# A change to a kernel

A Trainium2 kernel in raw Bass. Each change is traced through the code before it is run; then its result is given, and at the end why.

## The inputs

From the reference program:

~~~python
D_MODEL = 1024
BATCH = 1
SEQ = 256
DEPTH = 1
PLE_DIM = 256
CHUNK = 128
A_GROUPS = 8
A_GROUP_DIM = D_MODEL // A_GROUPS
A_WIDTH = A_GROUPS * A_GROUP_DIM
B_HEADS = 8
B_QK_DIM = 64
B_V_DIM = 2 * B_QK_DIM
B_QK_WIDTH = B_HEADS * 2 * B_QK_DIM
B_WIDTH = B_HEADS * B_V_DIM
Q_BLOCK = 128
ROPE_THETA = 10000.0
LN_EPS = 1e-5
RMS_EPS = 1e-5
DEEPNORM_ALPHA = (2 * DEPTH) ** 0.25
DEEPNORM_BETA = (8 * DEPTH) ** -0.25
IN_SIZES = (A_WIDTH, A_WIDTH, A_WIDTH, B_QK_WIDTH, B_QK_WIDTH, B_WIDTH, B_WIDTH, D_MODEL, D_MODEL)
IN_WIDTH = sum(IN_SIZES)
IN_OFFSETS = tuple(int(o) for o in np.cumsum(IN_SIZES)[:-1])
B_V_OFFSET = 3 * A_WIDTH + 2 * B_QK_WIDTH
MLA_HEADS = 8
MLA_Q_LORA = 256
MLA_KV_LORA = 128
MLA_NOPE = 64
MLA_ROPE = 32
MLA_V = 64
MLA_QK = MLA_NOPE + MLA_ROPE
MLA_WIDTH = MLA_HEADS * MLA_V
FOX_HEADS = 8
FOX_HEAD_DIM = 64
FOX_WIDTH = FOX_HEADS * FOX_HEAD_DIM
IN_COLS = MLA_Q_LORA + MLA_KV_LORA + MLA_ROPE + 3 * FOX_WIDTH + FOX_HEADS + 2 * D_MODEL
def setup_inputs(seed=0):
    out = dict(first_inputs(seed))
    for name, value in second_inputs(seed + 1).items():
        if name != "x":
            out[name + "_2"] = value
    return out
def setup_inputs(seed=0):
    import zlib
    import numpy as np
    out = dict(_drawn_inputs(seed))
    spreads = {}
    factors = {'a_ln_g': 5.131,
     'a_ln_b': 5.83,
     'a_b_s': 2.785,
     'b_lam_k1': 8.0,
     'b_lam_q2': 8.0,
     'b_subln_g': 6.486,
     'g_mix_norm_2': 3.579,
     'g_q_lat_2': 8.0,
     'g_kv_lat_2': 6.692,
     'g_final_2': 7.84,
     'g_ffn_norm_2': 2.908}
    for name, (base, spread) in spreads.items():
        noise = np.random.default_rng([zlib.crc32(name.encode()), seed]).standard_normal(out[name].shape)
        drawn = base * np.exp(spread * noise) if base else spread * noise
        out[name] = __import__('jax').numpy.asarray(drawn.astype(out[name].dtype))
    for name, factor in factors.items():
        out[name] = (out[name] * factor).astype(out[name].dtype)
    return out
~~~

## The kernel

This version passes the check below. Parts that the changes do not touch are left out, as marked.

~~~python
from contextlib import ExitStack
import concourse.bass as bass
from concourse import mybir
F32 = mybir.dt.float32
I32 = mybir.dt.int32
F32R = mybir.dt.float32r
ALU = mybir.AluOpType
ACT = mybir.ActivationFunctionType
AX = mybir.AxisListType
NS = 6
NH = 3
NE = 16
# ... lines 13 to 18 left out
class Queue:
    def __init__(self, sem):
        self.sem, self.n, self.ops, self.met = sem, 0, [], {}
    def wait(self, *tokens):
        for tok in tokens:
            if tok is None:
                continue
            sem, v = tok
            if self.met.get(id(sem), 0) < v:
                self.met[id(sem)] = v
                self.ops.append(lambda e, s=sem, v=v: e.wait_ge(s, v))
    def do(self, fn, *tokens, sig=True):
        self.wait(*tokens)
        if sig:
            self.n += 1
            self.ops.append(lambda e: fn(e).then_inc(self.sem, 1))
            return (self.sem, self.n)
        self.ops.append(fn)
        return None
    def dma(self, out, in_, sem, *tokens):
        self.wait(*tokens)
        sem[1] += 1
        self.ops.append(lambda e, o=out, i=in_, s=sem[0]: e.dma_start(o, i).then_inc(s, 16))
# ... lines 42 to 45 left out
def two_blocks(nc, D, out):
    ctx = ExitStack()
    with ctx:
# ... lines 49 to 55 left out
        def place(name, shape, dt=F32, at=None):
            n = 4
            for q in shape[1:]:
                n *= q
            off = pos[0] if at is None else at
            if at is None:
                pos[0] += -(-n // 32) * 32
            return nc.alloc_sbuf_tensor_at(name, shape, dt, offset=base + off)
# ... lines 64 to 73 left out
        gsb = place("gsb", [128, 2, 16])
        g8 = place("g8", [128, 16, 8])
        gslot = place("gslot", [128, 8])
        cnt = place("cnt", [128, 1], I32)
        rbuf = place("rbuf", [128, 2, 1024])
        gbuf = place("gbuf", [128, 2, 1024])
        X0 = pos[0]
        ring = place("ring", [128, NS, 2048])
        hl = place("hl", [128, NH, 2, 1024], F32R)
        Lh = [place(f"L{i}", [128, 2, 8, 256], F32R) for i in range(2)]
        X1 = pos[0]
        bs = place("bs", [128, 6, 2048])
        tri = place("tri", [128, 128])
        mneg = place("mneg", [128, 128])
        invf = place("invf", [128, 48])
        posi = place("posi", [128, 4], I32)
        trig = place("trig", [128, 6, 64])
        cs = place("cs", [128, 6, 64])
        identr = place("identr", [128, 128], F32R)
        mnegr = place("mnegr", [128, 256], F32R)
        macc = place("macc", [128, 2, 512])
        mla_o = place("mla_o", [128, 2, 512])
        ex = place("ex", [128, 3, 2, 384])
# ... lines 97 to 103 stand in the diff
        h3hl = place("h3hl", [128, 2, 2, 1024], F32R, at=X1 + 8 * K)
        xe = place("xe", [128, 1024], at=X1 + 24 * K)
        yy = place("yy", [128, 2, 1024], F32R, at=X1 + 28 * K)
        sh_ = place("sh_", [128, 2, 768], at=X1 + 28 * K)
# ... lines 108 to 115 stand in the diff
        junk = place("junk", [128, 2, 1024], at=X1 + 16 * K)
        xs = gbuf[:, 0, :]
        PS = [ctx.enter_context(nc.psum_tensor(f"ps{i}", [128, 512], F32)) for i in range(8)]
        T = Queue(newsem("pe"))
        V = Queue(newsem("dve"))
        A = Queue(newsem("act"))
        G = Queue(newsem("pool"))
        S = Queue(newsem("sp"))
        slot_sem = [[newsem(f"slot{i}"), 0] for i in range(NS)]
        c_sem = [newsem("consts"), 0]
        out_sem = [[newsem("outs0"), 0], [newsem("outs1"), 0]]
        sq_toks, outs_done, comb_last = [None, None], [None, None], [None, None]
        consts = (
            (ident[:, :], D["k_mats"][:, 0]), (tri[:, :], D["k_mats"][:, 1]),
            (stri[:, :], D["k_mats"][:, 2]), (mneg[:, :], D["k_mats"][:, 3]),
            (iota[:, :], D["k_iota"]), (cols[:, :], D["cols"]),
            (brd[:, :], bass.AP(D["small"].tensor, 0, [[0, 128], [1, 456]])),
            (invf[:, :], bass.AP(D["k_invf"].tensor, 0, [[0, 128], [1, 48]])), (posi[:, :], D["pos"]),
        )
        ctok = (c_sem[0], 16 * len(consts))
        onetok = V.do(lambda e: e.memset(ones[:, :], 1.0))
        loads, freed = [], {}
        loads2, freed2 = [], {}
        jobs, names = [], {}
        slot2_sem = [[newsem(f"slotb{i}"), 0] for i in range(NE)]
        def load(*parts):
            i = len(loads)
            loads.append(parts)
            sem = slot_sem[i % NS]
            sem[1] += len(parts)
            return i, (sem[0], 16 * sem[1])
        def slot(i):
            return ring[:, i % NS, :]
        def free(i, *toks):
            freed[i] = toks
        def load2(shape, src):
            i = len(loads2)
            loads2.append((shape, src))
            sem = slot2_sem[i % NE]
# ... lines 155 to 162 stand in the diff
            return w[:, a:b].rearrange("(k p) n -> p k n", p=128)
        banks = {"i": 0, "n": 8}
        bank_free = [()] * 8
        def bank():
            b = banks["i"]
            banks["i"] = (b + 1) % banks["n"]
            T.wait(*bank_free[b])
            bank_free[b] = None
            return b
        def bfree(b, *toks):
            bank_free[b] = toks
        def B(i):
            return rbuf[:, :, :] if i == 0 else bs[:, i - 1, :].rearrange("p (m n) -> p m n", m=2)
        def mm(o, l, r, start, stop, *toks, sig=False):
            return T.do(lambda e: e.matmul(o, l, r, start=start, stop=stop), *toks, sig=sig)
        def tr(o, i, *toks, sig=False, n=128):
            return T.do(lambda e: e.transpose(o, i, ident[0:n, 0:n]), *toks, sig=sig)
        def tt(o, a, b, op, *toks):
            return V.do(lambda e: e.tensor_tensor(o, a, b, op), *toks)
        def tsc(o, a, s1, s2, op0, op1, *toks):
            if s2 is None:
                return V.do(lambda e: e.tensor_scalar(o, a, s1, None, op0), *toks)
            return V.do(lambda e: e.tensor_scalar(o, a, s1, s2, op0, op1), *toks)
# ... lines 186 to 211 left out
        def block_of(name, half, W, a, width, k0, K):
            i, tok = load((0, [K, width], kn(W, a, a + width)[:, k0:k0 + K]))
            v = slot(i)[:, 0:K * width].rearrange("p (k n) -> p k n", k=K)
            add_pieces(name, half, i, tok, v, K, width)
        def add_pieces(name, half, i, tok, v, K, width):
            b = blocks.setdefault(name, [])
            while len(b) <= half:
                b.append([])
            names[i] = name
            for q in range(K // 2):
                b[half].append(len(pieces))
                pieces.append([i, tok, v[:, 2 * q:2 * q + 2, :], width, q == K // 2 - 1, None, None])
# ... lines 224 to 228 left out
        def vec(*names_):
            return load(*[(1024 * j, [1024], bass.AP(D[n].tensor, 0, [[0, 128], [1, 1024]])) for j, n in enumerate(names_)])
        def order(text):
            for n in text.split():
# ... lines 233 to 235 left out
                elif n[0] == "m":
                    c = int(n[1:])
                    mod_loads.append([load((0, [4, 512], kn(D["w_mod"], 512 * c, 512 * c + 512)[:, k0:k0 + 4]))
                                      for k0 in (0, 4)])
                elif n in ("pg0", "pg1", "ba0", "ba1", "bb0", "bb1", "wo0", "wo1", "wp0", "wp1"):
                    W = D[{"pg": "w_ple_gate", "ba": "w_branch_a", "bb": "w_branch_b", "wo": "w_out",
# ... lines 242 to 246 left out
                    other["wsT"] = load((0, [8, 128], D["wsT"]))
                elif n == "ln":
                    other[n] = vec("ln_g", "ln_b")
                elif n == "ple":
                    other["pT"] = load((0, [2, 256], D["pT"]))
                    i, tok = load((0, [2, 1024], kn(D["w_ple"], 0, 1024)))
                    v = slot(i).rearrange("p (k n) -> p k n", k=2)
                    for c in range(2):
                        add_pieces(n, c, i, tok, v[:, :, 512 * c:512 * c + 512], 2, 512)
                    pieces[-2][4] = False
                elif n == "c0":
                    for k0 in (0, 4):
                        i, tok = load((0, "cat", kn(W2_, 0, 416)[:, k0:k0 + 4]),
                                      (416, "cat", kn(W2_, 1952, 1960)[:, k0:k0 + 4]))
                        add_pieces(n, 0, i, tok, slot(i)[:, 0:4 * 424].rearrange("p (k n) -> p k n", k=4), 4, 424)
                elif n == "up":
                    other["qup"] = load((0, [2, 768], kn(D["w_q_up_2"], 0, 768)))
                    other["kvup"] = load((0, [1024], D["w_kv_up_2"]))
                elif n in ("om", "of"):
                    for c in range(2):
                        block_of(n, c, D["w_o_mla_2" if n == "om" else "w_o_fox_2"], 512 * c, 512, 0, 4)
                else:
                    a = {"fq": 416, "fk": 928, "fv": 1440, "g0": 1960, "g1": 2472, "g2": 2984, "g3": 3496}[n]
                    w8(n, W2_, a, a + 512)
# ... lines 271 to 277 stand in the diff
                g = prepared[0]
                prepared[0] += 1
                i, tok, src, width, last, _, _ = p = pieces[g]
                before = pieces[g - NH][6] if g >= NH else None
                while len(mod_boxes) < len(mod_loads) and mod_loads[len(mod_boxes)][0][0] < i:
                    mod_boxes.append(job(mod_steps(len(mod_boxes))))
                while i >= NS and i - NS not in freed:
                    assert jobs, names[i]
                    step_jobs(1)
                hi, lo = (hl[:, g % NH, j, 0:2 * width].rearrange("p (k n) -> p k n", k=2) for j in range(2))
                t1 = acp(hi, src, tok, before)
                if g % POOL == POOL - 1:
                    t2 = G.do(lambda e, lo=lo, src=src, hi=hi: e.tensor_tensor(lo, src, hi.bitcast(F32),
                                                                               ALU.subtract), t1, tok, before)
                else:
                    t2 = tt(lo, src, hi.bitcast(F32), ALU.subtract, t1, tok, before)
                p[5] = (t1, t2)
                p.append((hi, lo))
                step_jobs(STEPS)
                if last:
                    free(i, t1, *[pieces[x][5][1] for x in range(max(0, g - 1), g + 1) if pieces[x][0] == i])
        def job(gen):
            box = {"gen": gen}
            jobs.append(box)
# ... lines 302 to 357 left out
        su = {}
        def set_up():
# ... lines 360 to 375 left out
            mask_tok = [vcp(identr[:, :], ident[:, :], ctok)]
            mask_tok += [vcp(mnegr[:, 128 * i:128 * i + 128], mneg[:, :], ctok) for i in range(2)]
# ... lines 378 to 380 left out
            su.update(nlam=nlam_tok, cond=cond_tok, subg=subg_tok, mask=mask_tok, r1=rope1, r2=rope2)
# ... lines 382 to 384 left out
        def mod_steps(c):
            acc = macc[:, c % 2, :]
            t = None
            for h, (i, tok) in enumerate(mod_loads[c]):
                w = slot(i).rearrange("p (k n) -> p k n", k=4)
                for k in range(4):
                    if h == k == 0:
                        assert len(mod_toks) >= c - 1
                        t = tsc(acc, w[:, 0, :], cond[:, 0:1], None, ALU.mult, None, tok, su["cond"],
                                mod_toks[c - 2] if c > 1 else None)
                    else:
                        t = stt(acc, w[:, k, :], cond[:, 4 * h + k:4 * h + k + 1], acc, ALU.mult, ALU.add, t, tok)
# ... lines 397 to 405 left out
        def mod_pe(box):
            c, acc, t = finish(box)
            kind, half = c // 2, c % 2
            b = bank()
            if kind in (2, 5):
                j = 0 if kind == 2 else 1
                t = mm(PS[b][:, :], ones[:, :], acc, True, True, t, onetok, sig=True)
                mod_toks.append(t)
                o = GATES[:, j, 512 * half:512 * half + 512]
                t = tt(o, PS[b][:, :], o, ALU.add, t, g_tok)
            elif kind in (0, 1):
                for f in range(4):
                    t2 = mm(PS[b][:, f:f + 1], acc[:, 128 * f:128 * f + 128], ones[:, 0:1], True, True, t, onetok,
                            sig=f == 3)
                mod_toks.append(t2)
                o = modcol[:, kind, 4 * half:4 * half + 4]
                t = tt(o, PS[b][:, 0:4], cols[:, 8 + 8 * kind + 4 * half:12 + 8 * kind + 4 * half], ALU.add, t2, ctok)
            else:
                j = kind - 1
                for k in range(8):
                    t2 = mm(PS[b][64 * half:64 * half + 64, k:k + 1],
                            acc.rearrange("p (q k) -> p k q", k=8)[:, k, :], ones[:, 0:1], True, True, t, onetok,
                            sig=k == 7)
                mod_toks.append(t2)
                p = slice(64 * half, 64 * half + 64)
                t = tt(modcol[p, j, :], PS[b][p, 0:8], cols[p, 8 + 8 * j:16 + 8 * j], ALU.add, t2, ctok)
            bfree(b, t)
            mdone.append(t)
        def project(block, c, L, l_toks, width, evac):
            mod_sums()
            bb = [bank(), bank()]
            ps = blocks[block][c]
            for n, g in enumerate(ps):
                ensure(g + 3)
                hi, lo = pieces[g][7]
                for m in range(2):
                    o = PS[bb[m]][:, 0:width]
                    for k in range(2):
                        kk = 2 * n + k
                        xh, xo = (L[:, j, kk, 128 * m:128 * m + 128] for j in range(2))
                        first, last = n == 0 and k == 0, n == len(ps) - 1 and k == 1
                        mm(o, xh, hi[:, k, :], first, False, *pieces[g][5],
                           *(l_toks(m, kk) if callable(l_toks) else l_toks))
                        mm(o, xo, hi[:, k, :], False, False)
                        t = mm(o, xh, lo[:, k, :], False, last, sig=k == 1)
# ... lines 451 to 455 left out
            for m in range(2):
                bfree(bb[m], evac(m, bb[m], bfree_later[m]))
            yield t
        bfree_later = [None, None]
        def project32(lhs, lhs_toks, w, wtok, K, width, evac):
            for m in range(2):
                b = bank()
                for k in range(K):
                    t = mm(PS[b][:, 0:width], lhs[:, k, 128 * m:128 * m + 128], w[:, k, 0:width], k == 0, k == K - 1,
                           wtok, *lhs_toks, sig=k == K - 1)
# ... lines 466 to 472 left out
        def to_features(src, src_toks, dst_fn, nblk, width=128, group=4):
            toks = []
            for j0 in range(0, nblk, group):
                for m in range(2):
                    b = bank()
                    n = min(group, nblk - j0)
                    for j in range(n):
                        t = tr(PS[b][0:width, 128 * j:128 * j + 128], src(m, j0 + j), ctok, *src_toks, sig=j == n - 1)
                    t = dst_fn(m, j0, n, PS[b][0:width, 0:128 * n].rearrange("p (j t) -> p j t", j=n), t)
                    bfree(b, t)
                    toks.append(t)
# ... lines 484 to 488 left out
        def bc_last(ap, n):
            return ap.unsqueeze(len(ap.shape)).to_broadcast(list(ap.shape) + [n])
# ... lines 491 to 545 left out
        def layer_norm(buf, toks, g, b, gtok):
            for m in range(2):
                t = V.do(lambda e, m=m: e.bn_aggr(st[:, 64 + 2 * m:66 + 2 * m], st[:, 160 + 12 * m:172 + 12 * m]),
                         *toks)
            t1 = tsc(st[:, 68:70], st[:, 64:68].rearrange("p (m a) -> p m a", a=2)[:, :, 1], 1e-5, None, ALU.add, None, t)
            t1 = act(st[:, 68:70], st[:, 68:70], ACT.Sqrt, t1)
            for m in range(2):
                t = stt(buf[:, m, :], buf[:, m, :], st[:, 64 + 2 * m:65 + 2 * m], g, ALU.subtract, ALU.mult, t, gtok)
                yield
            t = V.do(lambda e: e.reciprocal(st[:, 70:72], st[:, 68:70]), t1, t)
            outs = []
            for m in range(2):
                outs.append(stt(buf[:, m, :], buf[:, m, :], st[:, 70 + m:71 + m], b, ALU.mult, ALU.add, t, gtok))
                yield
            return outs
        def root(m, t):
            v = st[:, 68 + m:69 + m]
            t = tt(v, st[:, 64 + 2 * m:65 + 2 * m], st[:, 65 + 2 * m:66 + 2 * m], ALU.add, *t)
            t = tsc(v, v, 1.0 / 1024, 1e-6, ALU.mult, ALU.add, t)
            t = act(v, v, ACT.Sqrt, t)
            return V.do(lambda e: e.reciprocal(st[:, 70 + m:71 + m], v), t)
        def square(junk, src, m, c, *toks):
            return act(junk, src, ACT.Square, *toks, accum_out=st[:, 64 + 2 * m + c:65 + 2 * m + c])
# ... lines 569 to 581 stand in the diff
                             ex_free[n % 3])
                if scale != 1.0:
                    for nm in nms:
                        t = tsc(nm, nm, scale, None, ALU.mult, None, t)
                for qt in range(2):
                    W = 128 * (qt + 1)
                    t2 = act(E[:, u, 128 * qt:128 * qt + W], PS[b][:, 128 * qt:128 * qt + W], ACT.Exp, t,
                             ex_free[n % 3], bias=nms[qt], scale=scale,
                             accum_out=st[:, st0 + 2 * qt + u:st0 + 2 * qt + u + 1])
                bfree(b, t2)
                r.append(t2)
            t = V.do(lambda e: e.reciprocal(st[:, st0 + 8:st0 + 12], st[:, st0:st0 + 4]), *r)
            return t
        ex_free = [None] * 3
        att_free = [None] * 2
        def turn(n, src, tok):
            m = len(src)
            ts = []
            for u in range(m):
                b = bank()
                for j in range(3):
                    t = tr(PS[b][:, 128 * j:128 * j + 128], src[u][:, 128 * j:128 * j + 128], tok, ctok, sig=j == 2)
                o = att[:, n % 2, 384 * u:384 * u + 384]
                t2 = cp(o, PS[b][:, 0:384], t, *(att_free[n % 2] or ()))
                bfree(b, t2)
                ts.append(t2)
            ex_free[n % 3] = t
            return ts
        def weigh(n, v, d, evac, *toks):
            m = len(v)
            b = bank()
            for qt in range(2):
                for u in range(m):
                    o = PS[b][:, (qt * m + u) * d:(qt * m + u) * d + d]
                    a = att[:, n % 2, 384 * u:384 * u + 384]
                    for kt in range(qt + 1):
                        j = 0 if qt == 0 else 2 - kt
                        t = mm(o, a[:, 128 * j:128 * j + 128], v[u](kt), kt == 0, kt == qt, *toks,
                               sig=(qt == 1 and u == m - 1 and kt == 1))
            att_free[n % 2] = (t,)
            bfree(b, evac(PS[b][:, 0:2 * m * d], t))
        g_tok = G.dma(gbuf[:, :, :], bass.AP(D["bgate"].tensor, 0, [[0, 128], [1024, 2], [1, 1024]]), [newsem("gb"), 0],
# ... lines 624 to 665 left out
        def rope_all(src, base, *toks):
            r = []
            for m in range(2):
                r.append((yield from rope(hv(ROT, m), hv(src, m), m, 32, 16, base, *toks)))
# ... lines 670 to 672 left out
        job_q = job(rope_all(RAW, 2, su["r1"], *got("q")))
# ... lines 674 to 689 left out
        def head_steps():
            at = {}
            for s in range(10):
                if s < 8:
# ... lines 694 to 699 left out
                    t = tsc(nr, rc.rearrange("p (q u) -> p q u", u=2)[:, :, 1], nlam, None, ALU.mult, None, t, su["nlam"])
                    E = ex[:, h % 3]
                    for qt in range(2):
                        sl = slice(128 * qt, 128 * qt + 128 * (qt + 1))
                        t = tsc(E[:, 0, sl], E[:, 0, sl], rc[:, 2 * qt:2 * qt + 1], None, ALU.mult, None, t)
                        t = stt(E[:, 0, sl], E[:, 1, sl], nr[:, qt:qt + 1], E[:, 0, sl], ALU.mult, ALU.add, t)
                    at[h] = t
                if 1 <= s < 9:
                    h1 = s - 1
                    at[h1] = turn(h1, [ex[:, h1 % 3, 0]], at[h1])
                if s >= 2:
                    h2 = s - 2
                    def ev(ps, t, h2=h2):
                        t = cp(OO[:, :, 128 * h2:128 * h2 + 128], ps.rearrange("p (m d) -> p m d", m=2), t, rope_done)
                        o_toks.append(t)
                        return t
                    weigh(h2, [lambda kt, h2=h2: VV[:, kt, 128 * h2:128 * h2 + 128]], 128, ev, *at[h2], *vt)
# ... lines 717 to 726 left out
        def keep_va(c):
            f = keep("va", VA, 512 * c, None, ACT.Gelu)
            def evac(m, b, t):
                t = f(m, b, t)
                va_s.append(stats(VA[:, m, 512 * c:512 * c + 512], m, c, t))
# ... lines 732 to 750 left out
        for m in range(2):
            for half in range(2):
                b = bank()
                for j in range(4):
                    gI = 4 * half + j
                    t = mm(PS[b][:, 128 * j:128 * j + 128], wsT[:, gI, :], VA[:, m, 128 * gI:128 * gI + 128], True, True,
                           ws_tok, *va_t, sig=j == 3)
# ... lines 758 to 775 left out
        def head_norm():
# ... lines 777 to 779 left out
            for m in range(2):
                c = slice(1024 * m, 1024 * m + 1024)
# ... lines 782 to 790 left out
            for m in range(2):
                o8 = O16[:, 8 * m:8 * m + 8, :]
                c = slice(1024 * m, 1024 * m + 1024)
                t2 = tt(o8, o8, bc_last(st[:, 96 + 8 * m:104 + 8 * m], 128), ALU.mult, t)
                yield
                t2 = tt(o8, o8, subg.unsqueeze(1).to_broadcast([128, 8, 128]), ALU.mult, t2, su["subg"])
                yield
                r.append(tt(oo[:, c], oo[:, c], zz_[:, c], ALU.mult, t2, *got("zb")))
# ... lines 799 to 804 left out
        i, tok = other["pT"]
        pF = slot(i)[:, 0:512].rearrange("p (k t) -> p k t", k=2)
        pL = place("pL", [128, 2, 2, 256], F32R, at=pos_att)
        ptok = split(pL[:, 0], pL[:, 1], pF, tok, att_pe)
# ... lines 809 to 850 left out
        for m in range(2):
# ... lines 852 to 855 left out
            x2.append(stt(R[:, m, :], R[:, m, :], mean(m), lg, ALU.subtract, ALU.mult, t, ltok))
        def affine(m):
            t = V.do(lambda e: e.reciprocal(st[:, 78 + m:79 + m], st[:, 76 + m:77 + m]), t1[m])
            for c in range(2):
                o = R[:, m, 512 * c:512 * c + 512]
                x2[m] = stt(o, o, st[:, 78 + m:79 + m], lb[:, 512 * c:512 * c + 512], ALU.mult, ALU.add, t, x2[m])
                sq.append(square(XN[:, m, 512 * c:512 * c + 512], o, m, c, x2[m], mt_pe))
# ... lines 863 to 869 left out
        for m in range(2):
            t = root(m, [sq[2 * m + 1]])
            xn.append(tsc(XN[:, m, :], R[:, m, :], st[:, 70:71], None, ALU.mult, None, t) if m == 0 else
# ... lines 873 to 914 left out
        for m in range(2):
            lat.append(tsc(PR[:, m, 0:256], PR[:, m, 0:256], st[:, 70 + m:71 + m], None, ALU.mult, None, tkv))
            lat.append(tsc(PR[:, m, 256:384], PR[:, m, 256:384], st[:, 142 + m:143 + m], None, ALU.mult, None, tkv))
# ... lines 918 to 947 left out
        def rope_lat():
            qr, kr = [], []
            for m in range(2):
                v = heads(QU, m, 96)[:, :, 64:96]
                qr.append((yield from rope(v, v, m, 16, 8, 4, lt_pe, su["r2"], *got("qu"))))
                yield
            for m in range(2):
# ... lines 955 to 957 left out
                kr.append(vcp(heads(KM, m, 96)[:, :, 64:96], PR[:, m, 384:416].unsqueeze(1).to_broadcast([128, 8, 32]),
# ... lines 959 to 983 left out
        b = bank()
        mm(PS[b][:, 0:8], tri[:, :], z[:, 0, :], True, True, lf_tok, ctok)
        mm(PS[b][:, 8:16], tri[:, :], z[:, 1, :], True, False)
        t = mm(PS[b][:, 8:16], ones[:, :], z[:, 0, :], False, True, sig=True)
# ... lines 988 to 990 left out
        for m in range(2):
            for buf, nm, acc, one, sg in ((FQ, "fq", 64, 65, 1.0), (FK, "fk", 65, 64, -1.0)):
# ... lines 993 to 995 left out
                (fq if sg > 0 else fk).append(t)
        om, of = [], []
        hold = {"n": 0}
        def pairs(qf, kf, v, toks, scale, sink, dst, *pre):
            at = {}
            for s in range(6):
                if s < 4:
# ... lines 1003 to 1006 left out
                    at[s] = (n, st0, t)
                if 1 <= s < 5:
                    n, st0, t = at[s - 1]
                    ts = turn(n, [ex[:, n % 3, 0], ex[:, n % 3, 1]], t)
                    at[s - 1] = (n, st0, ts)
                if s >= 2:
                    n, st0, ts = at[s - 2]
                    def ev(ps, t, p=s - 2, st0=st0):
# ... lines 1015 to 1018 left out
                        sink.append(t)
                        return t
                    weigh(n, [lambda kt, u=u, p=s - 2: v(2 * p + u, kt) for u in range(2)], 64, ev, *ts)
# ... lines 1022 to 1032 left out
        hs = pairs(lambda h: QM[0:96, h, :], lambda h: KMT[0:96, h, :], lambda h, kt: V2[:, kt, 64 * h:64 * h + 64],
# ... lines 1034 to 1045 left out
        hs = pairs(lambda h: QF[0:66, h, :], lambda h: KF[0:66, h, :], lambda h, kt: FV[:, kt, 64 * h:64 * h + 64],
# ... lines 1047 to 1086 left out
        isd, sdtok = load2([2, 1024], kn(D["w_sh_down_2"], 0, 1024))
        NP = 32
        ld = {}
        for E0 in range(0, 64, 2):
            for E in (E0, E0 + 1):
                ld[("g", E)] = load2([8, 256], D["w_exp_gate_2"][E].rearrange("(p k) n -> p k n", k=8))
                ld[("u", E)] = load2([8, 256], D["w_exp_up_2"][E].rearrange("(p k) n -> p k n", k=8))
            for E in (E0, E0 + 1):
                ld[("d", E)] = load2([2, 1024], kn(D["w_exp_down_2"][E], 0, 1024))
        rk = [root(m, [tk[("r2", m, c)] for c in range(2)]) for m in range(2)]
        xn = []
        for m in range(2):
            o, i_ = xp[:, m, :].rearrange("p (k f) -> p f k", k=8), R[:, m, :].rearrange("p (f k) -> p f k", k=8)
            xn.append(tsc(o, i_, st[:, 70:71], None, ALU.mult, None, rk[0]) if m == 0 else
# ... lines 1101 to 1110 left out
        wr = slot2(ir)[:, 0:512].rearrange("p (k n) -> p k n", k=8)
# ... lines 1112 to 1115 left out
        b = bank()
        for m in range(2):
            for k in range(8):
                t = mm(PS[b][:, 64 * m:64 * m + 64], ht3[:, k, 128 * m:128 * m + 128], wr[:, k, :], k == 0, k == 7,
                       rtok, *h3T, sig=k == 7)
        free2(ir, t)
# ... lines 1122 to 1131 left out
        for bb in range(4, 8):
            T.wait(*bank_free[bb])
        banks["i"], banks["n"] = banks["i"] % 4, 4
        first = [True]
        def acc_mm(m, c, l, r, last, *toks, sig=False):
            return mm(PS[4 + 2 * m + c][:, :], l, r, first[0], last, *toks, sig=sig)
        h3 = got("h3")
        wsg, wsu = (slot2(i).rearrange("p (k n) -> p k n", k=8) for i in (isg, isu))
        wsd = slot2(isd).rearrange("p (k n) -> p k n", k=2)
        sh = []
        def shared_hidden(m):
            b = bank()
            for w, tok, o in ((wsg, sgtok, 0), (wsu, sutok, 256)):
                for k in range(8):
                    t = mm(PS[b][:, o:o + 256], ht3[:, k, 128 * m:128 * m + 128], w[:, k], k == 0, k == 7, tok,
                           sig=k == 7 and o > 0)
            t = act(sh_[:, m, 0:256], PS[b][:, 0:256], ACT.Silu, t, xp_pe)
            t = tt(sh_[:, m, 0:256], sh_[:, m, 0:256], PS[b][:, 256:512], ALU.mult, t)
            bfree(b, t)
            sh.append(t)
# ... lines 1152 to 1167 left out
        t = tsc(pen, kp, 1.0, 1e30, ALU.subtract, ALU.mult, t)
        for m in range(2):
            c8 = CH[:, m, :].rearrange("p (g e) -> p g e", g=8)
            w8 = W72[:, m, 0:64].rearrange("p (g e) -> p g e", g=8)
            t = tt(w8, c8, bc_last(kp[:, m, :], 8), ALU.mult, t)
            t = tt(w8, w8, bc_last(pen[:, m, :], 8), ALU.add, t)
        for m in range(2):
            t = V.do(lambda e, m=m: e.max(mr[:, m, :], W72[:, m, 0:64]), t)
            t = V.do(lambda e, m=m: e.memset(mr[:, m, 6:8], 3e38), t)
            t = V.do(lambda e, m=m: e.match_replace(W72b[:, m, :], mr[:, m, :], W72[:, m, :], -3e38), t)
        sel_tok = tt(SEL, W72b[:, :, 0:64], W72[:, :, 0:64], ALU.not_equal, t)
        t = tt(GT, SEL, SC, ALU.mult, sel_tok, sc_tok)
        t = V.do(lambda e: e.tensor_reduce(st[:, 48:50], GT, AX.X, ALU.add), t)
        t = V.do(lambda e: e.reciprocal(st[:, 50:52], st[:, 48:50]), t)
        t = tt(GT, GT, bc_last(st[:, 50:52], 64), ALU.mult, t)
        gt_tok = tsc(GT, GT, 2.5, None, ALU.mult, None, t)
        shared_hidden(1)
        free2(isg, (T.sem, T.n))
        free2(isu, (T.sem, T.n))
        for m in range(2):
            b = bank()
            for j in range(2):
                t = tr(PS[b][:, 128 * j:128 * j + 128], sh_[:, m, 128 * j:128 * j + 128], sh[m], sig=j == 1)
# ... lines 1191 to 1205 stand in the diff
        mm(PS[b][:, 64:128], ones[:, :], SEL[:, 0, :], False, True)
        mm(PS[b][:, 128:192], ones[:, :], SEL[:, 0, :], True, False)
        t = mm(PS[b][:, 128:192], ones[:, :], SEL[:, 1, :], False, True, sig=True)
        t = stt(RK, PS[b][:, 0:128].rearrange("p (m e) -> p m e", m=2), 1.0, SEL, ALU.add, ALU.mult, t)
        rk_tok = tsc(RK, RK, 1.0, None, ALU.subtract, None, t)
        GTV = st[:, 112:240].rearrange("p (m e) -> p m e", m=2)
        gtv_tok = stt(GTV, RK, float(CAP), GT, ALU.is_ge, ALU.mult, rk_tok, gt_tok)
# ... lines 1213 to 1218 stand in the diff
                o = pp[:, i % 2, m, :].rearrange("p (e c) -> p e c", e=2)
                t = tt(o, iota[:, :].unsqueeze(1).to_broadcast([128, 2, CAP]), bc_last(RK[:, m, 2 * i:2 * i + 2], CAP),
                       ALU.is_equal, rk_tok, hist.get(("pt", i - 2)))
            hist[("sel", i)] = t
        def gather(i):
            bb = [bank(), bank()]
            for m in range(2):
                for j in range(2):
                    for c in range(2):
                        t = mm(PS[bb[c]][:, :], pp[:, i % 2, m, :], h3hl[:, j, m, 512 * c:512 * c + 512],
                               m == 0 and j == 0, m == 1 and j == 1, hist[("sel", i)], *h3, sig=m == 1 and j == 1)
                        if m == 1 and j == 1:
                            o = xs[:, 512 * c:512 * c + 512]
                            t2 = (vcp if c else acp)(o, PS[bb[c]][:, :], t, hist.get(("xt", i - 1)))
                            bfree(bb[c], t2)
                            hist[("xs", i, c)] = t2
        def gather_t(i):
            s = i % 2
            for half in range(2):
                b = bank()
                for j in range(4):
                    k = 4 * half + j
                    t = tr(PS[b][:, 128 * j:128 * j + 128], xs[:, 128 * k:128 * k + 128], hist[("xs", i, half)], sig=j == 3)
                o = xe[:, 512 * half:512 * half + 512]
                t2 = (vcp if half else acp)(o, PS[b][:, :], t, hist.get(("gu", i - 1)), xp_pe)
                bfree(b, t2)
                hist[("x", i, half)] = t2
            hist[("xt", i)] = t
        def turn_p(i):
            s = i % 2
            b = bank()
            for m in range(2):
                tr(PS[b][:, 128 * m:128 * m + 128], pp[:, s, m, :].bitcast(F32), hist[("sel", i)])
            for m in range(2):
                t = mm(PS[b][:, 256:258], pp[:, s, m, :].bitcast(F32), GT[:, m, 2 * i:2 * i + 2], m == 0, m == 1,
                       gt_tok, sig=m == 1)
            hist[("pt", i)] = t
            for e in range(2):
                p = slice(64 * e, 64 * e + 64)
                t2 = vcp(gslot[p, s:s + 1], PS[b][p, 256 + e:257 + e], t, hist.get(("hmul", i - 2)))
            hist[("gate", i)] = t2
            t3 = acp(ppt[:, s, :], PS[b][:, 0:256], t2, hist.get(("comb", i - 2)))
            bfree(b, t3)
            hist[("pT", i)] = t3
# ... lines 1263 to 1277 stand in the diff
            t1 = act(g_, PS[b][:, 0:256], ACT.Silu, t, hist.get(("hmul", i - 2)))
            t2 = stt(o, PS[b][:, 256:512], gslot[:, s:s + 1], g_, ALU.mult, ALU.mult, t1, hist[("gate", i)],
                     hist.get(("turn", i - 2)))
            bfree(b, t2)
            hist[("hmul", i)] = t2
        def turn_h(i):
            s = i % 2
            b = bank()
            for j in range(2):
                t = tr(PS[b][:, 128 * j:128 * j + 128], hh[:, 2 + s, 128 * j:128 * j + 128], hist[("hmul", i)],
                       sig=j == 1)
            hist[("turn", i)] = t
            t1 = acp(hh[:, 4 + s, :], PS[b][:, 0:256], t, hist.get(("down", i - 2)))
            bfree(b, t1)
            hist[("hT", i)] = t1
        def down(i):
            s = i % 2
            for c in range(2):
                b = bank()
                for j in range(2):
                    for e in range(2):
                        p = slice(64 * e, 64 * e + 64)
                        li, tok = ld[("d", 2 * i + e)]
                        t = mm(PS[b][p, :], hh[:, 4 + s, 128 * j + 64 * e:128 * j + 64 * e + 64],
                               slot2(li)[:, 1024 * j + 512 * c:1024 * j + 512 * c + 512], j == 0, j == 1, tok,
                               hist[("hT", i)], sig=(j == 1 and e == 1))
                hi, lo = (yy[:, j, 512 * c:512 * c + 512] for j in range(2))
                t1, t2 = split(hi, lo, PS[b][:, :], t, hist.get(("comb", i - 1)), sh_pe)
                bfree(b, t2)
                hist[("y", i, c)] = t2
            for e in range(2):
                free2(ld[("d", 2 * i + e)][0], t)
            hist[("down", i)] = t
        def combine(i, last):
            s = i % 2
            for m in range(2):
                for c in range(2):
                    for j in range(2):
                        t = acc_mm(m, c, ppt[:, s, 128 * m:128 * m + 128], yy[:, j, 512 * c:512 * c + 512],
                                   last and j == 1, hist[("pT", i)], hist[("y", i, 0)], hist[("y", i, 1)],
                                   sig=(c == 1 and j == 1))
                comb_last[m] = t
            hist[("comb", i)] = t
        selectors(0)
        selectors(1)
        gather(0)
        turn_p(0)
        gather_t(0)
        for i in range(NP):
            gate_up(i)
            if i + 1 < NP:
# ... lines 1329 to 1334 stand in the diff
                gather_t(i + 1)
            if i + 2 < NP:
                selectors(i + 2)
            down(i)
        combine(NP - 1, True)
        ov_w, ov_pe, ov_act, ov_dve = (newsem(n) for n in ("ov_w", "ov_pe", "ov_act", "ov_dve"))
        wg_, wu_, wd_ = (ring2[:, q, :] for q in range(3))
        wgk_, wuk_ = (w.rearrange("p (k n) -> p k n", k=8) for w in (wg_, wu_))
        wdk_ = wd_.rearrange("p (k n) -> p k n", k=2)
        comb_tok = hist[("comb", NP - 1)]
        gf_tok = G.dma(gfin[:, :], bass.AP(D["g_final_2"].tensor, 0, [[0, 128], [1, 1024]]), [newsem("gfin"), 0])
        def over(body):
            def f(e):
                many = e.value_load(cnt[0:1, 0:1], min_val=0, max_val=256)
                with e.If(many > CAP):
                    body(e)
            return f
        def ov_sync(e):
            with e.Fori(0, 64) as i:
                e.wait_ge(ov_pe, i * 4 + 1)
                e.dma_start(wg_.rearrange("p (k n) -> p k n", k=8), D["w_exp_gate_2"][bass.ds(i, 1)]
                            .rearrange("e (p k) n -> p (e k) n", k=8)).then_inc(ov_w, 16)
                e.dma_start(wu_.rearrange("p (k n) -> p k n", k=8), D["w_exp_up_2"][bass.ds(i, 1)]
                            .rearrange("e (p k) n -> p (e k) n", k=8)).then_inc(ov_w, 16)
                e.dma_start(wdk_, D["w_exp_down_2"][bass.ds(i, 1)]
                            .rearrange("e (k p) n -> p (e k) n", p=128)).then_inc(ov_w, 16)
            e.wait_ge(ov_pe, 4 * 64 + 1)
        def ov_tensor(e):
            e.sem_inc(ov_pe, 1)
            with e.Fori(0, 64) as i:
# ... lines 1365 to 1372 left out
                for m in range(2):
                    for j in range(2):
                        x = e.transpose(PS[2][:, 256 * m + 128 * j:256 * m + 128 * j + 128],
                                        sh_[:, m, 256 + 128 * j:384 + 128 * j], ident[:, :])
                x.then_inc(ov_pe, 1)
                e.wait_ge(ov_act, i * 3 + 3)
                for m in range(2):
                    for c in range(2):
                        for j in range(2):
                            x = e.matmul(PS[4 + 2 * m + c][:, :],
                                         sh_[:, m, 512 + 128 * j:640 + 128 * j],
# ... lines 1384 to 1386 left out
        def ov_scalar(e):
            with e.Fori(0, 64) as i:
                for m in range(2):
                    e.wait_ge(ov_pe, i * 4 + 2 + m)
                    e.activation(sh_[:, m, 0:256], PS[m][:, 0:256], ACT.Silu).then_inc(ov_act, 1)
                e.wait_ge(ov_pe, i * 4 + 4)
                e.activation(sh_[:, :, 512:768], PS[2][:, :].rearrange("p (m n) -> p m n", m=2), ACT.Copy)\
                 .then_inc(ov_act, 1)
        def ov_vector(e):
            with e.Fori(0, 64) as i:
                for m in range(2):
                    e.wait_ge(ov_act, i * 3 + 1 + m)
                    e.scalar_tensor_tensor(out=sh_[:, m, 256:512], in0=PS[m][:, 256:512],
                                           scalar=GTV[:, m, bass.ds(i, 1)], in1=sh_[:, m, 0:256],
# ... lines 1401 to 1403 left out
        for q, body in ((T, ov_tensor), (A, ov_scalar), (V, ov_vector)):
            q.wait(*others)
            q.ops.append(over(body))
        t = comb_tok
        for i, parts in enumerate(loads):
# ... lines 1409 to 1411 left out
            if i >= NS:
                S.wait(*freed[i - NS])
            sem = slot_sem[i % NS][0]
            for off, shape, src in parts:
                if shape == "cat":
                    dst = ring[:, i % NS, 0:4 * 424].rearrange("p (k n) -> p k n", k=4)[:, :, off:off + src.shape[2]]
                else:
# ... lines 1419 to 1421 left out
                    dst = ring[:, i % NS, off:off + n]
                    if len(shape) == 2:
                        dst = dst.rearrange("p (a b) -> p a b", a=shape[0])
                S.ops.append(lambda e, d=dst, s=src, q=sem: e.dma_start(d, s).then_inc(q, 16))
        for i, (shape, src) in enumerate(loads2):
            j = place2[i % NE]
            if i < NE:
                if j < 6:
                    S.wait(*freed[max(q for q in freed if q % NS == j)])
                elif j < 9:
                    S.wait([p[6] for g, p in enumerate(pieces) if g % NH == j - 6][-1])
                else:
                    S.wait(*([of_pe] if j in (11, 12) else [wp_pe] if j < 11 else used))
            else:
                S.wait(*freed2[i - NE])
            dst = slot2(i)[:, 0:shape[0] * shape[1]].rearrange("p (a b) -> p a b", a=shape[0])
            S.ops.append(lambda e, d=dst, s=src, q=slot2_sem[i % NE][0]: e.dma_start(d, s).then_inc(q, 16))
        S.wait(*others, *[(q[0], 16 * q[1]) for q in slot2_sem])
        S.ops.append(over(ov_sync))
# ... lines 1441 to 1448 left out
        for m in range(2):
            t = root(m, [sq_toks[m]])
            for c in range(2):
                cc = slice(512 * c, 512 * c + 512)
# ... lines 1453 to 1473 left out
def kernel(**inputs):
# ... lines 1475 to 1521 left out
    D = {k: nc.dram_tensor("in_" + k, v.shape, mb.dt.from_np(v.dtype), kind="ExternalInput").ap()
# ... lines 1523 to 1527 left out
~~~

## The check

Each version is built for the chip and then run in the instruction-level simulator with its race detector on. The run must end, and the outputs must be finite and agree with the reference within bounds. A version can fail by a data race, a semaphore race, a deadlock, NaN or inf, wrong values, a read of memory that it has not written, or a refusal by the build. The simulator fills memory that was never written with NaN and refuses most reads of bytes that still belong to an earlier tile. The race detector takes semaphore waits and drains, with what follows from them, as order. Queue order serves between TensorE's matmuls and transposes, except in the row-tile case below; on another engine it does not order a compute instruction's write after an earlier compute instruction's read, whatever the distance. It also counts as data races, when nothing orders them, two engines on one PSUM bank and 32-partition quadrant, reads included; two matmuls from different row tiles of one tiling mode into one bank and quadrant; and two Pool instructions in which different Q7 cores both read or both write the same 16 partitions, the cores being counted from each operand's start partition. A wait on an engine's compute instruction covers its earlier compute instructions. Most reads of SBUF or PSUM bytes last written under another tensor's name are refused, padding included.

## Change 1, to the kernel above

~~~diff
--- before.py
+++ after.py
@@ -97,7 +97,7 @@
         pos_att = pos[0]
         att = place("att", [128, 2, 768])
         assert base + pos[0] <= nc.sbuf_usable_end
-        ring2 = place("ring2", [128, 13, 2048], at=X0)
+        ring2 = place("ring2", [128, 3, 2048], at=X0)
         assert X0 + 13 * 8192 <= X1
         K = 1024
         ht3 = place("ht3", [128, 8, 256], at=X1)
@@ -108,8 +108,10 @@
         hh = place("hh", [128, 6, 256], at=X1 + 36 * K)
         pp = place("pp", [128, 2, 2, 128], F32R, at=X1 + 42 * K)
         ppt = place("ppt", [128, 2, 256], F32R, at=X1 + 44 * K)
+        slots_all = place("slots_all", [128, (X1 + 50 * K + (NE - 13) * 8192) // 4], at=0)
+        place_at = [(X0) // 4 + 2048 * j for j in range(13)] + \
+                   [(X1 + 50 * K) // 4 + 2048 * j for j in range(NE - 13)]
         gfin = place("gfin", [128, 1024], at=X1 + 46 * K)
-        ring3 = place("ring3", [128, NE - 13, 2048], at=X1 + 50 * K)
         assert base + X1 + 50 * K + (NE - 13) * 8192 <= nc.sbuf_usable_end
         xp = place("xp", [128, 2, 1024], at=X1 + 24 * K)
         fb = place("fb", [128, 2, 1024], at=X1 + 8 * K)
@@ -155,8 +157,12 @@
             sem[1] += 1
             return i, (sem[0], 16 * sem[1])
         def slot2(i):
-            j = place2[i % NE]
-            return ring2[:, j, :] if j < 13 else ring3[:, j - 13, :]
+            a = place_at[place2[i % NE]]
+            return slots_all[:, a:a + 2048]
+        def both_slots(i, k):
+            a, b = (place_at[place2[q % NE]] for q in (i, i + 1))
+            v = slots_all[:, a + 256 * k:a + 256 * k + 256]
+            return bass.AP(v.tensor, v.offset, [list(v.ap[0]), [b - a, 2], [1, 256]])
         def free2(i, *toks):
             freed2[i] = toks
         def kn(w, a, b):
@@ -271,7 +277,7 @@
         mod_loads, mod_boxes = [], []
         order("i10 i11 i6 i7 m0 i8 i9 m1 i4 i5 m2 i0 i1 m3 i2 i3 m4 aln i16 i17 i12 m5 i13 m6 i14 m7 i15 pg0 pg1 ple "
               "ba0 ba1 bb0 bb1 wo0 wo1 ln c0 fq up fk m8 fv m9 g0 g1 m10 g2 m11 g3 om of wp0 wp1")
-        place2 = [(len(loads) + q) % NS for q in range(NS)] + [11, 12, 6, 7, 8, 9, 10, 13, 14, 15]
+        place2 = [(len(loads) + q) % NS for q in range(NS)] + [11, 12, 6, 7, 8, 9, 13, 14, 10, 15]
         prepared = [0]
         def ensure(n):
             while prepared[0] < min(n, len(pieces)):
@@ -569,13 +575,17 @@
         def scores(n, q, k, scale, toks, st0):
             E = ex[:, n % 3]
             r = []
+            bb = [bank(), bank()]
             for u in range(2):
-                b = bank()
+                mm(PS[bb[u]][:, 0:256], identr[:, :], mnegr[:, :], True, False, *su["mask"])
+            for j, (qt, kt) in enumerate(((0, 0), (1, 1), (1, 0))):
+                for u in range(2):
+                    r.append(mm(PS[bb[u]][:, 128 * j:128 * j + 128], q(u)[:, 128 * qt:128 * qt + 128],
+                                k(u)[:, 128 * kt:128 * kt + 128], j == 2, j >= 1, *toks, sig=j == 2))
+            pe_toks, r = r[-2:], []
+            for u in range(2):
+                b, t = bb[u], pe_toks[u]
                 nms = [st[:, st0 + 4 + 2 * qt + u:st0 + 5 + 2 * qt + u] for qt in range(2)]
-                mm(PS[b][:, 0:256], identr[:, :], mnegr[:, :], True, False, *su["mask"])
-                for j, (qt, kt) in enumerate(((0, 0), (1, 1), (1, 0))):
-                    t = mm(PS[b][:, 128 * j:128 * j + 128], q(u)[:, 128 * qt:128 * qt + 128],
-                           k(u)[:, 128 * kt:128 * kt + 128], j == 2, j >= 1, *toks, sig=j == 2)
                 for qt in range(2):
                     o = PS[b][:, 128 * qt:256 * qt + 128]
                     t = V.do(lambda e, o=o, nm=nms[qt]: e.tensor_reduce(nm, o, AX.X, ALU.max, negate=True), t,
@@ -1191,15 +1201,6 @@
             t = acp(sh_[:, m, 512:768], PS[b][:, 0:256], t)
             bfree(b, t)
             sh[m] = t
-        for c in range(2):
-            for m in range(2):
-                for j in range(2):
-                    first[0] = j == 0
-                    t = acc_mm(m, c, sh_[:, m, 512 + 128 * j:640 + 128 * j], wsd[:, j, 512 * c:512 * c + 512], False,
-                               sh[m], sdtok, sig=(c == 1 and m == 1 and j == 1))
-        free2(isd, t)
-        sh_pe = t
-        first[0] = False
         b = bank()
         mm(PS[b][:, 0:64], stri[:, :], SEL[:, 0, :], True, True, sel_tok, ctok)
         mm(PS[b][:, 64:128], stri[:, :], SEL[:, 1, :], True, False)
@@ -1213,6 +1214,16 @@
         t = V.do(lambda e, b=b: e.tensor_reduce(st[:, 52:53], PS[b][:, 128:192], AX.X, ALU.max), rk_tok)
         cnt_tok = vcp(cnt[:, :], st[:, 52:53], t)
         bfree(b, cnt_tok)
+        def shared_down():
+            for c in range(2):
+                for m in range(2):
+                    for j in range(2):
+                        first[0] = j == 0
+                        t = acc_mm(m, c, sh_[:, m, 512 + 128 * j:640 + 128 * j], wsd[:, j, 512 * c:512 * c + 512], False,
+                                   sh[m], sdtok, sig=(c == 1 and m == 1 and j == 1))
+            free2(isd, t)
+            return t
+            first[0] = False
         hist = {}
         def selectors(i):
             for m in range(2):
@@ -1263,15 +1274,15 @@
         def gate_up(i):
             s = i % 2
             b = bank()
-            for w, o in (("g", 0), ("u", 256)):
-                for k in range(8):
-                    for e in range(2):
-                        p = slice(64 * e, 64 * e + 64)
-                        li, tok = ld[(w, 2 * i + e)]
-                        t = mm(PS[b][p, o:o + 256], xe[:, 128 * k + 64 * e:128 * k + 64 * e + 64],
-                               slot2(li)[:, 256 * k:256 * k + 256], k == 0, k == 7, tok,
-                               hist[("x", i, 0)], hist[("x", i, 1)], sig=(k == 7 and e == 1))
+            for k in range(8):
                 for e in range(2):
+                    p = slice(64 * e, 64 * e + 64)
+                    (ig, gtok), (iu, utok) = (ld[(w, 2 * i + e)] for w in "gu")
+                    t = mm(PS[b][p, :].rearrange("p (w n) -> p w n", w=2), xe[:, 128 * k + 64 * e:128 * k + 64 * e + 64],
+                           both_slots(ig, k), k == 0, k == 7, gtok, utok,
+                           hist[("x", i, 0)], hist[("x", i, 1)], sig=(k == 7 and e == 1))
+            for e in range(2):
+                for w in "gu":
                     free2(ld[(w, 2 * i + e)][0], t)
             hist[("gu", i)] = t
             g_, o = hh[:, s, :], hh[:, 2 + s, :]
@@ -1329,6 +1340,8 @@
                 gather(i + 1)
             if i:
                 combine(i - 1, False)
+            else:
+                sh_pe = shared_down()
             turn_h(i)
             if i + 1 < NP:
                 turn_p(i + 1)
~~~

### Trace

1. Hunks in order.
   - `ring2` shrinks from 13 slots to 3.
   - `ring3` goes. `slots_all` at offset 0 covers all 16 slots, with offsets in `place_at`.
   - `slot2` slices `slots_all`; `both_slots` builds a two-slot AP.
   - `place2` entries 12 to 14 change from 10, 13, 14 to 13, 14, 10.
   - `scores` takes both banks first and interleaves u.
   - The shared down projection (PS[4..7], `sh_`, `wsd`, `sh_pe`) leaves its place for `shared_down()`, called at trip i=0.
   - `gate_up` issues one 512-column matmul per (k, e) instead of two of 256.

2. Does `slots_all` address the old bytes? From X0: `ring` 6*8192 = 49152, `hl` 3*2*1024*4 = 24576, `Lh` 2*16384 = 32768, total 106496 = 13*8192, so X1 = X0 + 106496. Slot j<13 was X0+8192j and is now element X0/4+2048j. Slots 13 to 15 start at X1+50K, as `ring3` did. The end equals the asserted end, so no space is added.

3. Is a slot read under a different name from the one it was written under? The loading DMA writes `slot2(i)[:, 0:...]`; `wr`, `wsg`, `wsu`, `wsd`, `down` and `both_slots` all read through `slots_all`. `ring2[:, q, :]` with q<3 serves the overflow path alone, where `ov_sync` writes `wg_`, `wu_` and `wd_` before their use. Names agree.

4. Are the pairs for `both_slots` sound? Four load2 calls (router, shared gate, up, down by the names used) appear to precede the experts; the exact line is left out for three of them. Expert loads go g, u, g, u, d, d, so u is always g+1. With g at 4, 6, 10, 12, 16 and so on, `i % 16` is even and i+1 does not wrap. Pairs from `place2`: (6,7) gives 11,12; (10,11) gives 8,9; (12,13) gives 13,14; (14,15) gives 10,15.

5. Is the step legal? The widest is 10 to 15: byte 174080 less 81920 = 92160, or 23040 elements, below the 32768 that the Trainium skill's SBUF page gives as failing a 16-bit `step_elem`. The first six entries are `(L+q) % 6`. If L is odd, one pair is 5,0 with step -10240 elements. That also fits signed 16 bits, and the skill's VectorE page measures a backward step of a row, though not on TensorE; L's parity rests on left-out lines. The start plus the step stays inside the row of `slots_all`, so the pattern neither runs past the row nor needs another partition. Dim 0 is the tensor's own row step.

6. `gate_up` shapes: rhs [128,2,256], out `PS[b][p, :]` as [64,2,256], 512 fp32, exactly one bank. Gate lands in 0:256 and up in 256:512, as the Silu and `stt` read them. k==0 starts, k==7 stops. e=0 writes partitions 0-63 and e=1 64-127, different quadrants, so one start does not clear the other's bits. K is 128 for both, so there are no row tiles. Waits `gtok, utok` cover both loads. The final signal at k=7, e=1 is the last instruction, and all four slots are freed on it.

7. Does the new `place2` order unguard a first load? Index 12 goes to slot 13 and waits `used`; 13 to slot 14, `used`; 14 to slot 10, `wp_pe`. Slots 9 and 10 are `Lh[0]`. Each slot keeps the wait tied to its place. The `used` wait comes one load earlier on the sync queue, so a cycle needs `used` to depend on load 12, the gate weights of expert 3, first needed by `gate_up(1)`. The list is defined in left-out lines; nothing printed ties it to the expert loop.

8. `scores`: mask on bank 0, mask on bank 1, then (j0,u0), (j0,u1), (j1,u0), (j1,u1), (j2,u0), (j2,u1). Per bank the order is mask start over 0:256, accumulate 0:128, accumulate 128:256, then start on 256:384. That last start clears bits after the first two regions are finished and leaves their data. `r` receives None for j<2 and tokens for j=2, so `r[-2:]` is the token for u=0 and the one for u=1. `b, t = bb[u], pe_toks[u]` pairs them rightly, then `r` restarts empty for the ACT tokens.

9. Could interleaving collide? If q(u) and k(u) start at partition 64u, two row tiles alternate, but u=0 writes only bb[0] and u=1 only bb[1], consecutive banks of the rotation. VectorE reads bb[0] after pe_toks[0], the last write there, while the PE may still write bb[1], another bank. In `scores` no yield sits between taking and freeing, so it leaves none of its own banks with `bank_free` None.

10. `shared_down` ends with `return t` before `first[0] = False`. Does `first` stay True for `combine`? Inner trips set True at j=0 and False at j=1. The last trip is c=1, m=1, j=1, so it ends False. Each of PS[4..7] gets start=True once, and `combine(0)` at i=1 accumulates. The dead line costs nothing.

11. Is anything overwritten before the delayed read? `sh_` lies at X1+28K to 34K. Before `shared_down`, ACT and VectorE write `pp` at 42K, `ppt` 44K, `xe` 24K to 28K, `hh` 36K, and `xs` in `gbuf`; none meets it. `yy` at 28K to 36K is written by `down(0)`, after `sh_pe = shared_down()` is bound, and `split(...)` waits `sh_pe`. Weights: load isd+16 waits `freed2[isd]`, set from the returned signal.

12. Can that delay deadlock? With isd=3, load 19 waits for it. `shared_down` comes after `gate_up(0)`, which needs loads 4 to 7, and `gather(1)`, which needs none. `sdtok` is load 3. No cycle.

13. Waits removed with the block: `sh[m]`, ACT tokens on the PE, and `sdtok`. Does a later write of `pp` or `ppt` need them against old ACT reads? VectorE's `tt` in `shared_hidden` already waits for the Silu, which follows all earlier ACT work. The next matmuls name `sel_tok`. ACT copies into `xs` wait PE tokens of their own, and those into `ppt` wait `t2` of VectorE, which waits for the PE. Banks 4 to 7 were awaited before `banks["n"]` became 4, and `shared_down` touches those alone, while rotation stays in 0 to 3.

14. Weighing: no printed line yields a fault. The riskiest new access is the strided two-slot rhs; the slot arithmetic of steps 2 and 5, plus `gtok, utok`, closes it. The late shared projection is closed by `sh_pe` in `down` and by `first[0]` ending False. What remains is the unseen parity of L and the definition of `used`. The forecast is a pass.

Verdict before the run: it passes the check (chance of passing: 84 in 100).

### Result

The version passed the check.

## Why change 1 passed

A near version read memory that it had not written, or went out of bounds:

~~~text
RuntimeError: Attempt to read data for sbuf tensor slots_all_91 (id: 49) accessed memory that's potentially conflicting with
  - ring2_82 (line 63, 
~~~

From that version to this one:

~~~diff
--- before.py
+++ after.py
@@ -98,5 +98,5 @@
         att = place("att", [128, 2, 768])
         assert base + pos[0] <= nc.sbuf_usable_end
-        ring2 = place("ring2", [128, 13, 2048], at=X0)
+        ring2 = place("ring2", [128, 3, 2048], at=X0)
         assert X0 + 13 * 8192 <= X1
         K = 1024
@@ -113,5 +113,4 @@
                    [(X1 + 50 * K) // 4 + 2048 * j for j in range(NE - 13)]
         gfin = place("gfin", [128, 1024], at=X1 + 46 * K)
-        ring3 = place("ring3", [128, NE - 13, 2048], at=X1 + 50 * K)
         assert base + X1 + 50 * K + (NE - 13) * 8192 <= nc.sbuf_usable_end
         xp = place("xp", [128, 2, 1024], at=X1 + 24 * K)
@@ -159,6 +158,6 @@
             return i, (sem[0], 16 * sem[1])
         def slot2(i):
-            j = place2[i % NE]
-            return ring2[:, j, :] if j < 13 else ring3[:, j - 13, :]
+            a = place_at[place2[i % NE]]
+            return slots_all[:, a:a + 2048]
         def both_slots(i, k):
             a, b = (place_at[place2[q % NE]] for q in (i, i + 1))
~~~

The change could most easily have broken in the new two-slot operand of `gate_up`. `both_slots` reads gate and up weights through the tensor `slots_all`, so the loading DMA must write them under that name. It does: its destination is `slot2(i)[:, 0:shape[0] * shape[1]]`, and `slot2` now returns `slots_all[:, a:a + 2048]`.

In the near version `slot2` still returned `ring2[:, j, :]` or `ring3[:, j - 13, :]`, while `both_slots` read `slots_all`. The addresses matched, but the names did not. The message reports a read of `slots_all_91` conflicting with `ring2_82`. The matmul operand `both_slots(ig, k)` is the likely reader, since the message names only tensors. The deciding rule comes from the check: most reads of bytes last written under another tensor's name are refused.

The addresses hold too. X1 - X0 is 49152 + 24576 + 32768 = 106496 bytes, or 13 slots of 8192, and `place_at` puts slots 13 to 15 from X1 + 50K, where `ring3` stood. The widest pair step, slot 10 to 15, is 92160 bytes or 23040 elements, below the 32768 that the SBUF page of the Trainium skill shows failing. The remaining `ring2[:, q, :]`, with q below 3, serves the overflow path, where `ov_sync` writes those bytes through it before use.

The trace in hindsight. The forecast was right. Step 3 decided it: it asked whether any slot is written under one name and read under another, and found the DMA, `down` and `both_slots` all on `slots_all`. The near version fails on exactly that point. Steps 2, 4 and 5 add the address, pair and step counts, and they recount correctly.

One attribution in step 5 is false: the backward step of a row was measured on VectorE, but the skill's SBUF page states it, not its VectorE page. Step 4's list also omits the pair (8,9), which gives slots 6,7, a step of 2048 elements. 

Step 4 rested on left-out load2 lines, step 5 on the unseen parity of `len(loads)`, and step 7 on the unseen list `used`. The pass settles for the simulator that the build accepts the two-slot operand and that no cycle arises through `used`. It does not show the parity, and a run on the chip is not run.

To carry over. When a new access pattern spans several slots through one covering tensor, check that the DMA write that last fills those bytes before it, and every other read of that data, goes through that same tensor name, then check that the slot offsets and the step between slots match the old layout and fit the step field.
